# A change to a kernel

A Trainium2 kernel in raw Bass. Each change is traced through the code before it is run; then its result is given, and at the end why.

## The inputs

From the reference program:

~~~python
D_MODEL = 1024
BATCH = 1
SEQ = 1024
DEPTH = 1
CHUNK = 64
GMLP_BLOCK = 128
GMLP_WIDTH = D_MODEL
GMLP_GROUPS = 8
GMLP_GROUP_DIM = GMLP_WIDTH // GMLP_GROUPS
CONV_WIDTH = D_MODEL
CONV_K = 3
PEER_HEADS = 8
PEER_KEY_DIM = 256
PEER_HALF = PEER_KEY_DIM // 2
PEER_N_KEYS = 128
PEER_N_EXPERTS = PEER_N_KEYS * PEER_N_KEYS
PEER_TOPK = 16
PEER_TOKEN_BLOCK = 128
IN_COLS = 2 * GMLP_WIDTH + 3 * CONV_WIDTH + 2 * D_MODEL
DEEPNORM_ALPHA = (2.0 * DEPTH) ** 0.25
DEEPNORM_BETA = (8.0 * DEPTH) ** -0.25
LN_EPS = 1e-5
kernel_name = "hybrid_gmlp_shortconv_peer_deepnorm_adaln"
_drawn_inputs = setup_inputs
def setup_inputs(seed: int = 0) -> dict:
    key = jax.random.key(seed)
    ks = jax.random.split(key, 24)
    nrm = lambda k, shape, s: jax.random.normal(k, shape, jnp.float32) * s
    L, D = DEPTH, D_MODEL
    gate_bias = jnp.concatenate([jnp.zeros((2 * D,)), jnp.ones((D,))] * 2)
    return {
        "x": nrm(ks[0], (BATCH, SEQ, D), 1.0),
        "c": nrm(ks[1], (BATCH, D), 1.0),
        "w_cond": nrm(ks[2], (L, D, 6 * D), 0.5 * D ** -0.5),
        "b_cond": gate_bias[None] + nrm(ks[3], (L, 6 * D), 0.02),
        "w_in": nrm(ks[4], (L, D, IN_COLS), D ** -0.5),
        "gmlp_ln_g": 1.0 + nrm(ks[5], (L, GMLP_WIDTH), 0.05),
        "gmlp_ln_b": nrm(ks[6], (L, GMLP_WIDTH), 0.02),
        "w_spatial": nrm(ks[7], (L, GMLP_GROUPS, GMLP_BLOCK, GMLP_BLOCK), GMLP_BLOCK ** -0.5),
        "b_spatial": 1.0 + nrm(ks[8], (L, GMLP_GROUPS, GMLP_BLOCK), 0.1),
        "conv_w": nrm(ks[9], (L, CONV_K, CONV_WIDTH), CONV_K ** -0.5),
        "p_a": nrm(ks[10], (L, GMLP_WIDTH, D), DEEPNORM_BETA * GMLP_WIDTH ** -0.5),
        "p_b": nrm(ks[11], (L, CONV_WIDTH, D), DEEPNORM_BETA * CONV_WIDTH ** -0.5),
        "w_o": nrm(ks[12], (L, D, D), DEEPNORM_BETA * D ** -0.5),
        "ln1_g": 1.0 + nrm(ks[13], (L, D), 0.05),
        "ln1_b": nrm(ks[14], (L, D), 0.02),
        "w_q_peer": nrm(ks[15], (L, D, PEER_HEADS * PEER_KEY_DIM), D ** -0.5),
        "sub_keys": nrm(ks[16], (L, PEER_HEADS, 2, PEER_N_KEYS, PEER_HALF), PEER_HALF ** -0.5),
        "expert_u": nrm(ks[17], (L, PEER_N_EXPERTS, D), D ** -0.5),
        "expert_v": nrm(ks[18], (L, PEER_N_EXPERTS, D), DEEPNORM_BETA),
        "ln2_g": 1.0 + nrm(ks[19], (L, D), 0.05),
        "ln2_b": nrm(ks[20], (L, D), 0.02),
    }
def setup_inputs(seed=0):
    import zlib
    import numpy as np
    out = dict(_drawn_inputs(seed))
    spreads = {}
    factors = {'gmlp_ln_b': 4.299, 'ln2_b': 2.951}
    for name, (base, spread) in spreads.items():
        noise = np.random.default_rng([zlib.crc32(name.encode()), seed]).standard_normal(out[name].shape)
        drawn = base * np.exp(spread * noise) if base else spread * noise
        out[name] = __import__('jax').numpy.asarray(drawn.astype(out[name].dtype))
    for name, factor in factors.items():
        out[name] = (out[name] * factor).astype(out[name].dtype)
    return out
~~~

## The kernel

This version passes the check below. Parts that the changes do not touch are left out, as marked.

~~~python
from contextlib import ExitStack
import numpy as np
import concourse.bass as bass
from concourse import mybir
ALU = mybir.AluOpType
ACT = mybir.ActivationFunctionType
F32 = mybir.dt.float32
F16 = mybir.dt.float16
U32 = mybir.dt.uint32
I32 = mybir.dt.int32
AX_X = mybir.AxisListType.X
P = 128
D = 1024
S = 1024
KD = D // P
NB = S // P
GROUPS = 8
HEADS = 8
NKEYS = 128
TOPK = 16
HT = 512
UC = 256
# ... lines 23 to 25 left out
AS = 16.0
DESCALE = 1.0 / (WS * AS)
# ... lines 28 to 33 left out
U_U = U_CONV + N_CONV
U_MERGE = U_U + N_U
U_O = U_MERGE + N_MERGE
U_Q = U_O + N_O
NGRP = 32
NSP = 2
# ... lines 40 to 46 stand in the diff
N_HEAD = 2 * HEADS
EARLY = (N_HEAD + N_TAIL + N_SPREAD + N_POST) // 2
U_VE = U_POST + N_POST
U_LATE = U_VE + 2 * EARLY
T_V = 0
T_CONV = T_V + 8 * N_V
# ... lines 53 to 55 left out
T_Q = T_O + 8 * N_O
T_TAIL = T_Q + 12 * HEADS
T_SPREAD = T_TAIL + 4 * N_TAIL
T_POST = T_SPREAD + 4 * N_SPREAD
T_LATE = T_POST + 4 * N_POST
U_LAST = U_LATE + 2 + 4 * (NGRP - 1 - EARLY)
COND1 = 2 * D // UC
A_HT = COND1
A_COND2 = A_HT + 16
A_MIX = NCOND + 16
A_H2T = A_MIX + 16
A_IDX = A_H2T + 16
A_END = A_IDX + 6
# ... lines 69 to 75 stand in the diff
LATE_AHEAD = 12
END_ORDER = [*range(DB, NB), *range(DB)]
E_CONV = 1
E_U = E_CONV + 8
E_MERGE = E_U + 4
E_END = E_MERGE + 8
def trunk_layer(nc, x, c_col, w_cond, b_cond, w_front, ln_g, ln_b, w_spat, b_spat, conv_w,
                ln1_g, ln1_b, keys_t, u_units, u_rows, expert_v, v_rows, ln2_g, ln2_b, out):
    with ExitStack() as ctx:
        def sb(name, shape, dt=F32):
            return ctx.enter_context(nc.sbuf_tensor(name, shape, dt))
        def sem(name):
            return ctx.enter_context(nc.semaphore(name))
# ... lines 89 to 96 left out
        par = sb("par", [P, 3, D])
        ring = sb("ring", [P, 4, HT])
        ident = sb("ident", [P, P])
        iota_i = sb("iota_i", [P, P], I32)
        iota_f = sb("iota_f", [P, TOPK])
        cw = sb("cw", [P, KD, 3])
        ccol = sb("ccol", [P, KD])
        cth = sb("cth", [P, KD])
        cols = sb("cols", [P, 4, KD])
        stats = sb("stats", [P, NB, 4, 6])
        mv = sb("mv", [P, NB, 2])
        vare = sb("vare", [P, NB])
        std = sb("std", [P, NB])
        rstd = sb("rstd", [P, NB])
# ... lines 111 to 117 stand in the diff
            return v.bitcast(dt) if dt != F32 else v
        def v3(ap, a):
            return ap.rearrange("p (a b) -> p a b", a=a)
        xt = v3(view(R1, 0, 8192), NB)
        ya_hi = v3(view(R1, 0, 4096, F16), KD)
        ya_lo = v3(view(R1, 4096, 4096, F16), KD)
        yb_hi = v3(view(R2, 0, 4096, F16), KD)
        yb_lo = v3(view(R2, 4096, 4096, F16), KD)
        x2 = v3(view(R2, 0, 8192), NB)
        mod = view(R3, 0, 6144)
        crep = v3(view(R3, 6144, 1024), KD)
# ... lines 129 to 157 left out
        i1_all = view(R3, 10244, 1024).rearrange("p (b h k) -> p b h k", b=NB, h=HEADS)
        i2_all = view(R3, 11268, 1024).rearrange("p (b h k) -> p b h k", b=NB, h=HEADS)
        s_all = view(R3, 12292, 1024).rearrange("p (b h k) -> p b h k", b=NB, h=HEADS)
# ... lines 161 to 164 left out
        oh_keys = view(R3, 3328, 4 * 512, F16).rearrange("p (r c k t) -> p r c k t", r=4, c=2, t=4)
        oh_gate = view(R3, 5376, 4 * 512, F16).rearrange("p (r c k t) -> p r c k t", r=4, c=2, t=4)
        gbuf = [view(*at, 4096).rearrange("p (k t) -> p k t", t=32) for at in ((R2, 0), (R3, 7424))]
        h2_sp = v3(view(R2, 6144, 2048), NSP)
        rows = [par[:, 0, :], par[:, 1, :], par[:, 2, :], view(R3, 12800, 1024)]
        idx_sp = view(R3, 13824, SLOTS, U32)
        gate_sp = view(R3, 13824 + SLOTS, SLOTS)
# ... lines 172 to 178 left out
        psU = [ctx.enter_context(nc.psum_tensor(f"psU{i}", [P, 512], F32)) for i in range(4)]
        psX = [ctx.enter_context(nc.psum_tensor(f"psX{i}", [P, 512], F32)) for i in range(4)]
# ... lines 181 to 195 left out
        a_stored = [sem(f"a_stored{r}") for r in range(4)]
# ... lines 197 to 209 left out
        rows_in = sem("rows_in")
        slots_ready = sem("slots_ready")
        h2_ready = sem("h2_ready")
        idx_step = sem("idx_step")
        row_in = [sem(f"row_in{i}") for i in range(4)]
        row_used = sem("row_used")
# ... lines 216 to 222 left out
        tile_ready = sem("tile_ready")
# ... lines 224 to 234 left out
        gate_ready = sem("gate_ready")
        oh_keys_ready = sem("oh_keys_ready")
        oh_ready = sem("oh_ready")
        g_ready = sem("g_ready")
        g_free = sem("g_free")
# ... lines 240 to 246 left out
        def wait(eng, s, value):
            if not isinstance(value, int) or value > 0:
                eng.wait_ge(s, value)
# ... lines 250 to 252 left out
        def _(sp):
# ... lines 254 to 256 left out
            sp.dma_start(xt, x.rearrange("(b p) d -> p b d", p=P)).then_inc(x_in, 16)
# ... lines 258 to 269 left out
            sp.dma_start(par[:, 0, :], ln_g.partition_broadcast(P)).then_inc(consts_in, 16)
            sp.dma_start(par[:, 1, :], ln_b.partition_broadcast(P)).then_inc(consts_in, 16)
# ... lines 272 to 290 left out
            sp.wait_ge(tile_ready, T_O - 4)
            sp.wait_ge(mod_stored, 16)
            sp.dma_start(par[:, 0, :], mod_dram[0, 2 * D:3 * D].partition_broadcast(P)).then_inc(par_in, 16)
            sp.dma_start(x2, x.rearrange("(b p) d -> p b d", p=P)).then_inc(x2_in, 16)
            sp.dma_start(par[:, 1, :], ln1_g.partition_broadcast(P)).then_inc(par_in, 16)
            sp.dma_start(par[:, 2, :], ln1_b.partition_broadcast(P)).then_inc(par_in, 16)
            load_pairs(U_O + 2, U_O + 4)
            def load_u(n, e, p):
                sp.wait_ge(lo_done, n - 1)
                sp.dma_start(stage[:, p, :], u_units[e]).then_inc(stage_in[p], 16)
            def load_v(n, g, half):
                sp.wait_ge(lo_done, n - 1)
                sp.dma_start(stage[:, half, :].rearrange("p (j d) -> p j d", j=4),
                             expert_v[g][:, :, half * HT:half * HT + HT]).then_inc(stage_in[half], 16)
# ... lines 305 to 310 left out
            load_u(U_Q + 1, 0, 1)
            sp.wait_ge(x1_ready, 1)
            sp.dma_start(keys_sb, keys_t).then_inc(keys_in, 16)
            def load_head_pair(i, first):
                for q in range(2):
                    if first + q:
                        sp.wait_ge(lo_done, i * 6 + (U_Q + 3 * q - 1))
                        sp.dma_start(stage[:, q, :], front_units(i * 2 + (U_Q + q))).then_inc(stage_in[q], 16)
                    for e in range(2):
                        if first + q + e:
                            load_u(i * 6 + (U_Q + 3 * q + 1 + e), i * 4 + (2 * q + e), (q + 1 + e) % 2)
            load_head_pair(0, 0)
            with sp.Fori(1, HEADS // 2) as i:
                load_head_pair(i, 1)
            for k in range(N_TAIL + 3):
                load_u(U_TAIL + k, N_HEAD + k, k % 2)
            sp.wait_ge(sc_ready, 4 * HEADS)
            for k in range(2):
                sp.dma_start(par[:, k, :], mod_dram[0, (3 + k) * D:(4 + k) * D].partition_broadcast(P)).then_inc(rows_in, 16)
            def spread_unit(b4, n, load):
                for b in range(2):
                    sp.wait_ge(g_free, b4 * 8 + 8 * (b + 1))
                    sp.dma_start(g_dram[:, :, b4 + b, :].rearrange("g p n -> p g n"),
                                 gbuf[b].rearrange("p (g j) t -> p g (j t)", g=NGRP)).then_inc(g_stored[b], 16)
                load(n)
            with sp.Fori(0, N_SPREAD // 2 - 1) as i:
# ... lines 337 to 350 stand in the diff
                sp.wait_ge(a_stored[r], 16 * 2 * EARLY)
            def next_early(c):
                sp.wait_ge(a_free, c + 1)
                sp.dma_start(A_t, a_dram[c + 1]).then_inc(a_in, 16)
                sp.wait_ge(g_used, c + 1)
                load_gates(c + 1)
                load_v(c * 2 + (U_VE + 3), c + 1, 1)
            with sp.Fori(0, EARLY - 2) as c:
                next_early(c)
                load_v(c * 2 + (U_VE + 4), c + 2, 0)
            next_early(EARLY - 2)
            load_u(U_LATE, 2 * EARLY, 0)
# ... lines 363 to 374 left out
            sp.wait_ge(a_free, NGRP)
# ... lines 376 to 378 left out
            for n, b in enumerate(END_ORDER):
                sp.wait_ge(y_ready, n + 1)
                sp.dma_start(out[b * P:(b + 1) * P, :], xt[:, b, :]).then_inc(out_stored, 16)
            sp.wait_ge(out_stored, 16 * NB)
        @block.gpsimd
        def _(pool):
# ... lines 385 to 392 left out
            def store_acts(t, g, half):
                for r in range(4):
                    pool.wait_ge(tile_free, t + (r + 1))
                    pool.dma_start(a_dram[g, :, 2 * half + r // 2, (r % 2) * HD:(r % 2 + 1) * HD],
                                   ring[:, r, 0:HD]).then_inc(a_stored[r], 16)
            with pool.Fori(0, HEADS) as h:
                for half in range(2):
                    store_acts(h * 12 + (T_Q + 4 * half + 4), h, half)
# ... lines 401 to 451 stand in the diff
                pool.wait_ge(pool_step, n + 1)
                pool.tensor_tensor(xt[:, b, :], xt[:, b, :], par_end[:, 2, :], ALU.add).then_inc(y_ready, 1)
        @block.scalar
        def _(act):
            def make_hi(p, pair):
                act.wait_ge(stage_in[p], pair * 16 + 16 * (COND1 // 2 + 1))
                nc.scalar.activation(w_hi[:, p, :], stage[:, p, :], ACT.Copy, scale=WS).then_inc(hi_done, 1)
            def evacuate(t, dst, src, func=ACT.Copy, scale=DESCALE):
                act.wait_ge(tile_ready, t + 1)
                nc.scalar.activation(dst, src, func, scale=scale).then_inc(tile_free, 1)
            def root(k, blocks=slice(0, NB)):
# ... lines 463 to 469 left out
            def h_hi_tiles(first, done):
                for a in range(16):
                    k, half = a % 8, a // 8
                    act.wait_ge(aux_free, first + a + 1)
# ... lines 474 to 513 left out
            def early_acts(t, e):
                for r in range(4):
                    wait(act, a_stored[r], e * 16)
                    evacuate(t + r, ring[:, r, 0:HD], psU[r][:, 0:HD], ACT.Gelu_apprx_tanh)
            def heads(i):
                for q in range(2):
# ... lines 520 to 523 left out
                    wait(act, sc_ready, i * 8 + 4 * (q - 1))
                    feature_unit(t, qb[q])
                    next_hi(0)
                    wait(act, sc_used, i * 2 + (q - 1))
                    for b in range(4):
                        act.wait_ge(sc_ready, i * 8 + (4 * q + b + 1))
                        nc.scalar.activation(sc[q][:, 2 * b:2 * b + 2, :, :].rearrange("p b h k -> p (b h k)"),
                                             psX[b][:, :], ACT.Copy).then_inc(sc_free, 1)
# ... lines 532 to 535 left out
            with act.Fori(1, HEADS // 2) as i:
                heads(i)
            for k in range(2):
                early_acts(T_TAIL + 4 * k, N_HEAD + k)
                make_hi(k, (U_TAIL + 2) // 2)
            act.wait_ge(s_shift, 1)
            s_flat = s_all.rearrange("p b h k -> p (b h k)")
            nc.scalar.activation(s_flat, s_flat, ACT.Exp).then_inc(s_exp, 1)
            for k in range(2, N_TAIL):
                early_acts(T_TAIL + 4 * k, N_HEAD + k)
                make_hi(k % 2, (U_TAIL + k + 2) // 2)
            def collect(i):
# ... lines 548 to 555 stand in the diff
                        for q in range(4):
                            act.wait_ge(g_ready, i * 32 + (16 * u + 4 * r + q + 1))
                            at = 16 * (r % 2) + 4 * q
# ... lines 559 to 574 stand in the diff
                    make_hi(half, pair)
                gelu_dots(c, m, k)
            def late_acts(t, g, pair):
                act.wait_ge(a_free, g)
                for half in range(2):
                    for j in range(2):
                        for r in range(2):
# ... lines 582 to 588 stand in the diff
            late_acts(T_LATE, EARLY, (U_LATE + 2) // 2)
            with act.Fori(0, NGRP - 1 - EARLY) as i:
                late_acts(i * 8 + (T_LATE + 8), i + (EARLY + 1), i * 2 + (U_LATE + 4) // 2)
                after_v(i + EARLY, i * 2 + (U_LATE + 6) // 2, i * 2 * K_LATE + (LAG + 2 * S_LATE + K_LATE), K_LATE)
            for n, b in enumerate(END_ORDER):
                root(5 + n, slice(b, b + 1))
        @block.vector
        def _(dve):
# ... lines 597 to 599 left out
            def step(ins):
                count[0] += 1
                return ins.then_inc(dve_step, 1)
            def settle():
                dve.wait_ge(dve_step, base[0] + count[0])
# ... lines 605 to 613 left out
            def make_lo(n, p):
                dve.wait_ge(hi_done, n + 1)
                V.scalar_tensor_tensor(w_lo[:, p, :], stage[:, p, :], WS, w_hi[:, p, :],
                                       ALU.mult, ALU.subtract).then_inc(lo_done, 1)
            def split(hi, lo, src, scale, done):
                step(V.tensor_scalar(hi, src, scale, None, ALU.mult))
                settle()
                V.scalar_tensor_tensor(lo, src, scale, hi, ALU.mult, ALU.subtract).then_inc(done, 1)
# ... lines 622 to 627 left out
            def aggregate(blocks, parts):
# ... lines 629 to 631 left out
                at = slice(blocks[0], blocks[-1] + 1)
                V.tensor_scalar(vare[:, at], mv[:, at, 1], EPS, None, ALU.add).then_inc(var_ready, 1)
            def normalise(k, dst, src, done, blocks=range(NB)):
                dve.wait_ge(std_ready, k + 1)
                at = slice(blocks[0], blocks[-1] + 1)
                step(V.reciprocal(rstd[:, at], std[:, at]))
                settle()
                for b in blocks:
                    ins = V.tensor_scalar(dst[:, b, :], src[:, b, :], mv[:, b, 0:1], rstd[:, b:b + 1],
# ... lines 641 to 643 left out
                    else:
                        ins.then_inc(done, 1)
            def row(ap, blocks=NB):
                return ap.unsqueeze(1).to_broadcast([P, blocks, ap.shape[1]])
            def split_h(first, before, shift, scale):
                for a in range(16 + 2):
                    if a < 16:
                        k = a % 8
                        dve.wait_ge(aux_ready, first + a + 1)
                        wait(dve, h_split, before + a - 3 if a >= 4 else 0)
                        V.tensor_scalar(ring[:, a % 4, :], psX[a % 4][:, :], cols[:, scale, k:k + 1],
                                        cols[:, shift, k:k + 1], ALU.mult, ALU.add).then_inc(aux_free, 1)
                    if a >= 2:
                        k, half = (a - 2) % 8, (a - 2) // 8
                        dve.wait_ge(th_ready, before + a - 1)
                        at = slice(half * HT, (half + 1) * HT)
                        V.tensor_tensor(h_lo[:, k, at], ring[:, (a - 2) % 4, :], h_hi[:, k, at],
                                        ALU.subtract).then_inc(h_split, 1)
# ... lines 662 to 671 left out
            def cond_rows(u, a):
                dve.wait_ge(aux_ready, a + 1)
                part = mod[:, u * UC:(u + 1) * UC]
                V.tensor_tensor(part, psX[a % 4][:, 0:UC], part, ALU.add).then_inc(aux_free, 1)
# ... lines 676 to 683 left out
            V.tensor_copy(crep, cth[:, :].unsqueeze(2).to_broadcast([P, KD, P])).then_inc(crep_ready, 1)
# ... lines 685 to 707 left out
            V.tensor_tensor(xt, xt, row(par[:, 1, :]), ALU.add).then_inc(norm_ready, 1)
            columns(2, 3)
            def conv(i):
                for q in range(2):
# ... lines 712 to 718 left out
                    V.tensor_tensor(evAd, evAd, evB, ALU.mult).then_inc(ev_free, 1)
# ... lines 720 to 738 left out
            for a in range(16):
                g, half = a // 2, a % 2
                dve.wait_ge(aux_ready, A_MIX + a + 1)
                V.tensor_tensor(mixb[:, g, half * HT:(half + 1) * HT].rearrange("p (n i) -> p n i", n=4),
                                psX[a % 4][:, :].rearrange("p (n i) -> p n i", n=4),
                                bs_b[:, g:g + 1, :].to_broadcast([P, 4, P]), ALU.add).then_inc(aux_free, 1)
# ... lines 745 to 752 left out
            def merge(i):
# ... lines 754 to 759 left out
                V.scalar_tensor_tensor(evAd, evB, 1.0, evAd, ALU.add, ALU.mult).then_inc(ev_free, 1)
# ... lines 761 to 772 left out
            for u in range(N_O):
                make_lo(U_O + u + 2, u % 2)
                dve.wait_ge(tile_free, T_O + 8 * (u + 1))
                at = slice(u * UC, (u + 1) * UC)
# ... lines 777 to 787 left out
            for k, blocks in enumerate(halves):
# ... lines 789 to 794 left out
                else:
                    V.tensor_tensor(part, part, row(par[:, 2, :], 4), ALU.add).then_inc(x1_ready, 1)
# ... lines 797 to 821 left out
            def rank(i):
                for q in range(2):
# ... lines 824 to 837 left out
                    def slot(dst):
# ... lines 839 to 858 left out
            repeat(0, HEADS // 2, 264, rank)
            s3 = s_all.rearrange("p b h k -> p (b h) k")
            rows3 = [P, NB * HEADS, TOPK]
            step(V.tensor_copy(rsum, s3[:, :, 0]))
            settle()
            V.tensor_tensor(s3, s3, rsum.unsqueeze(2).to_broadcast(rows3), ALU.subtract).then_inc(s_shift, 1)
            for k in range(2):
                make_lo(U_TAIL + 2 + k, k)
            dve.wait_ge(s_exp, 1)
            step(V.tensor_reduce(rsum, s3, AX_X, ALU.add))
            settle()
# ... lines 870 to 876 stand in the diff
            for b in range(NSP):
                step(V.scalar_tensor_tensor(by_slot(weight_sp)[:, b], i1_all[:, DB + b], float(NKEYS),
                                            i2_all[:, DB + b], ALU.mult, ALU.add))
                step(V.tensor_copy(by_slot(gate_sp)[:, b], s_all[:, DB + b]))
            settle()
            V.tensor_copy(idx_sp, weight_sp[:, :]).then_inc(slots_ready, 1)
            dve.wait_ge(rows_in, 32)
            step(V.tensor_scalar(par[:, 1, :], par[:, 1, :], 1.0, None, ALU.add))
            for b in range(NSP):
                step(V.tensor_scalar(h2_sp[:, b, :], xt[:, DB + b, :], mv[:, DB + b, 0:1],
                                     rstd[:, DB + b:DB + b + 1], ALU.subtract, ALU.mult))
            settle()
# ... lines 889 to 894 stand in the diff
                at = slice(half * HT, (half + 1) * HT)
                dve.wait_ge(aux_ready, A_IDX + a + 1)
                if kind < 2:
                    V.tensor_copy(keys_t16[:, kind, at], psX[a % 4][:, :]).then_inc(aux_free, 1)
                else:
                    V.tensor_scalar(g_t[:, at], psX[a % 4][:, :], GS, None, ALU.mult).then_inc(aux_free, 1)
            dve.wait_ge(aux_free, A_END)
            step(V.tensor_copy(gates16[:, 0, :], g_t))
# ... lines 903 to 908 stand in the diff
                    return at.unsqueeze(2).to_broadcast([P, 2, P, 4])
                def gate(u, q):
                    dve.wait_ge(oh_keys_ready, i * 32 + (16 * u + q + 1))
                    both = oh_keys[:, q % 4, 1:2, :, :].to_broadcast([P, 2, P, 4])
                    V.tensor_tensor(oh_gate[:, q % 4, :, :, :], both, tokens(gates16, u, q), ALU.mult).then_inc(oh_ready, 1)
                for u in range(2):
                    for q in range(16):
                        if q == 4:
                            make_lo(i * 2 + (U_SPREAD + u + 1), (u + 1) % 2)
                        wait(dve, g_ready, i * 32 + (16 * u + q - 3))
                        keys = iota_k4.unsqueeze(1).to_broadcast([P, 2, P, 4])
                        V.tensor_tensor(oh_keys[:, q % 4, :, :, :], keys, tokens(keys_t16, u, q),
# ... lines 921 to 924 left out
            onehots(0)
            with dve.Fori(1, N_SPREAD // 2) as i:
                onehots(i)
            make_lo(U_POST + 1, 1)
            dve.wait_ge(g_ready, DT // 4)
# ... lines 930 to 936 stand in the diff
                V.scalar_tensor_tensor(rows[buf], rows[buf], 1.0, h2_sp[:, sc_ % NSP, :], ALU.mult, ALU.mult,
                                       accum_out=dots[:, j:j + 1]).then_inc(row_used, 1)
            def v_row(slot, m, sc_, r):
                buf, n = r
                dve.wait_ge(row_in[buf], n)
                dve.wait_ge(row_used, m - 1)
                dst = acc[:, DB + sc_ % NSP, :]
                w = weight_sp[:, slot:slot + 1] if isinstance(slot, int) else weight_sp[:, bass.ds(slot, 1)]
                V.scalar_tensor_tensor(dst, rows[buf], w, dst, ALU.mult, ALU.add).then_inc(row_used, 1)
            def weigh(n, slots, k):
                dve.wait_ge(gelu_ready, n)
                V.scalar_tensor_tensor(weight_sp[:, slots], dots[:, 0:k], WS * AS, gate_sp[:, slots],
                                       ALU.mult, ALU.mult).then_inc(weight_ready, 1)
            def sparse(i, c, k, sections, s0):
                def at(a, const):
# ... lines 952 to 954 left out
                def op(kind, j):
                    m = m0 + j + (k if kind is v_row else 0)
                    buffer = (m % 4, at(per * 4, 16 * (m // 4 + 1)))
                    first = () if j else (lambda: dve.wait_ge(weight_ready, at(sections, c + 1)),)
                    def run():
                        for f in first:
                            f()
                        if kind is u_row:
                            u_row(j, None, s0 + LAG + j, buffer)
                        else:
                            v_row(at(k * sections, s0 + j), at(per, m), s0 + j, buffer)
                    return run
                def end():
                    where = s0 + LAG
                    weigh(at(sections, c + 2), slice(where, where + k) if i is None else
                          bass.ds(at(k * sections, where), k), k)
                return [op(u_row, j) for j in range(k)] + [op(v_row, j) for j in range(k)], end
# ... lines 972 to 977 stand in the diff
                    if j == 0:
                        dve.wait_ge(g_in, g * 16 + 16)
                    a = A_t[:, j, :].rearrange("p (n t) -> p n t", n=DT // 32)
                    ins = V.scalar_tensor_tensor(a, a, AS, G_t[:, :, j, :], ALU.mult, ALU.mult)
                    if j < 3:
                        step(ins)
                    else:
                        ins.then_inc(g_used, 1)
                def hi():
                    dve.wait_ge(g_used, g + 1)
                    settle()
                    step(V.tensor_scalar(c_hi[p], A_t, 1.0, None, ALU.mult))
                def lo():
                    settle()
                    V.tensor_tensor(c_lo[p], A_t, c_hi[p], ALU.subtract).then_inc(a_free, 1)
                return [lambda j=j: product(j) for j in range(4)] + [hi, lo]
            def gather_out(c, n, between=()):
                between = list(between)
                count_ = len(between)
                for half in range(2):
                    for b in range(DB):
                        dve.wait_ge(v_ready, c * VT + (DB * half + b + 1))
                        dst = acc[:, b, half * HT:(half + 1) * HT]
                        V.tensor_tensor(dst, psX[(DB * half + b) % 4][:, :], dst, ALU.add).then_inc(v_free, 1)
# ... lines 1002 to 1011 left out
            def early(i, p):
# ... lines 1013 to 1016 left out
                first = pieces[0]
                pieces[0] = lambda: (start(), first())
                ops, end = sparse(i, p, K_EARLY, 2, p * K_EARLY)
                gather_out(g, i * 4 + (U_VE + 2 + 2 * p), mixed(pieces, ops))
                end()
# ... lines 1022 to 1028 stand in the diff
            repeat(0, (EARLY - 1) // 2, 8, early_pair)
            ops, end = sparse(None, EARLY - 1, K_GAP, 1, S_GAP)
            gather_out(EARLY - 1, U_LATE, ops[:12])
            for op in ops[12:]:
                op()
            end()
            for p in range(2):
                make_lo(U_LATE + 2 + p, p)
# ... lines 1037 to 1053 left out
            dve.wait_ge(tile_free, T_LATE + 8 * (NGRP - EARLY))
# ... lines 1055 to 1066 left out
            dve.wait_ge(weight_ready, NGRP)
            last_rows = list(range(LAG))
            for half in range(2):
                for b in range(DB):
                    t = DB * half + b
                    dve.wait_ge(v_ready, VT * (NGRP - 1) + t + 1)
                    dst = acc[:, b, half * HT:(half + 1) * HT]
                    V.tensor_tensor(dst, psX[t % 4][:, :], dst, ALU.add).then_inc(v_free, 1)
                    if half == 0:
# ... lines 1076 to 1079 left out
                        if b == DB - 1:
                            dve.wait_ge(row_used, 2 * SLOTS)
                            for n in range(NSP):
                                close(n, DB + n)
                                if n:
                                    finish(n - 1, DB + n - 1)
                    else:
                        dve.wait_ge(v_free, VT * (NGRP - 1) + t + 1)
                        close(NSP + b, b)
                        finish(NSP + b - 1, b - 1 if b else NB - 1)
            finish(NB - 1, DB - 1)
        @block.tensor
        def _(pe):
            mm = nc.tensor.matmul
# ... lines 1094 to 1105 stand in the diff
            def feature_unit(n, p, t, hi, lo, between=None, tokens=HT):
                pe.wait_ge(lo_done, n + 1)
                w = w_unit(p, UC)
                for j in range(2):
                    for half in range(2):
                        r = 2 * j + half
                        wait(pe, tile_free, t + (r - 3))
# ... lines 1113 to 1121 stand in the diff
                pe.wait_ge(lo_done, n + 1)
                w = w_unit(p, UC)
                for b in range(NB):
                    wait(pe, tile_free, t + (b - 3))
                    product(psU[b % 4][:, 0:UC],
                            [lambda k, s=s: (hi, lo)[s][:, k, b * P:(b + 1) * P] for s in range(2)],
                            [lambda k, s=s: w[s][:, k, :] for s in range(2)],
                            range(KD)).then_inc(tile_ready, 1)
            def transposes(first, src, half):
                for k in range(KD):
                    ps = aux_tile(first + 8 * half + k)
                    for b in range(4):
                        ins = nc.tensor.transpose(ps[:, b * P:(b + 1) * P], src[:, 4 * half + b, k * P:(k + 1) * P],
                                                  ident[:, :])
                    ins.then_inc(aux_ready, 1)
            def cond_unit(w, a):
                w = w.rearrange("p (k n) -> p k n", k=KD)
                ps = aux_tile(a)
                for k in range(KD):
                    ins = mm(ps[:, 0:UC], crep[:, k, :], w[:, k, :], start=(k == 0), stop=(k == KD - 1))
                ins.then_inc(aux_ready, 1)
# ... lines 1143 to 1161 left out
            for a in range(16):
                g, half = a // 2, a % 2
                ps = aux_tile(A_MIX + a)
                for b in range(4):
                    ins = mm(ps[:, b * P:(b + 1) * P], xt[:, 4 * half + b, g * P:(g + 1) * P], ws_t[:, g, :],
                             start=True, stop=True)
                ins.then_inc(aux_ready, 1)
# ... lines 1169 to 1183 left out
            def heads(i):
                for q in range(2):
# ... lines 1186 to 1188 left out
                    for b2 in range(4):
                        wait(pe, sc_free, i * 8 + (4 * (q - 1) + b2 + 1))
                        for m in range(4):
                            b, half = 2 * b2 + m // 2, m % 2
                            keys = keys_sb[:, bass.ds(i * 4 + (2 * q + half), 1), :].rearrange("p a k -> p (a k)")
                            ins = mm(psX[b2][:, m * P:(m + 1) * P], qb[q][:, half, b * P:(b + 1) * P], keys,
                                     start=True, stop=True)
                        ins.then_inc(sc_ready, 1)
                    for e in range(2):
                        expert_unit(n + (1 + e), (q + 1 + e) % 2, t + (4 + 4 * e))
# ... lines 1199 to 1205 stand in the diff
            for a in range(6):
                kind, half = a // 2, a % 2
                ps = aux_tile(A_IDX + a)
                src = (i1_all, i2_all, s_all)[kind].rearrange("p b h k -> p b (h k)")
# ... lines 1210 to 1235 stand in the diff
                for half in range(2):
                    pe.wait_ge(lo_done, n + (half + 1))
                    w = w_unit(half, HT)
                    for b in range(DB):
                        t = DB * half + b
                        if not (first and t < 4):
                            pe.wait_ge(v_free, c * VT + (t - 3))
                        product(psX[t % 4][:, :],
# ... lines 1244 to 1305 left out
~~~

## The check

Each version is built for the chip and then run in the instruction-level simulator with its race detector on. The run must end, and the outputs must be finite and agree with the reference within bounds. A version can fail by a data race, a semaphore race, a deadlock, NaN or inf, wrong values, a read of memory that it has not written, or a refusal by the build. The simulator fills memory that was never written with NaN and refuses most reads of bytes that still belong to an earlier tile.

## Change 1, to the kernel above

~~~diff
--- before.py
+++ after.py
@@ -40,7 +40,7 @@
 DB = NB - NSP
 DT = DB * P
 HD = DT // 2
-N_TAIL, N_SPREAD, N_POST = 4, DT // 64, 2
+N_TAIL, N_SPREAD, N_POST = 6, DT // 64, 4
 U_TAIL = U_Q + 3 * HEADS
 U_SPREAD = U_TAIL + N_TAIL
 U_POST = U_SPREAD + N_SPREAD
@@ -69,7 +69,7 @@
 VT = 2 * DB
 SLOTS = NSP * HEADS * TOPK
 LAG = 16
-K_EARLY, K_LATE = 4, 12
+K_EARLY, K_LATE = 5, 12
 K_GAP = SLOTS - LAG - (EARLY - 1) * K_EARLY - (NGRP - 1 - EARLY) * K_LATE
 S_GAP = (EARLY - 1) * K_EARLY
 S_LATE = S_GAP + K_GAP
@@ -111,7 +111,7 @@
         unread = sb("unread", [P, 1])
         dots = sb("dots", [P, LAG])
         weight_sp = sb("weight_sp", [P, SLOTS])
-        idx_now = sb("idx_now", [P, 2 * K_LATE + LAG], U32)
+        idx_now = sb("idx_now", [P, 2, max(K_LATE, K_GAP) + LAG], U32)
         carrier = sb("carrier", [P, 2])
         def view(region, at, n, dt=F32):
             v = region[:, at:at + n]
@@ -337,14 +337,16 @@
                 for u in range(2):
                     spread_unit(i * 4 + 2 * u, i * 2 + (U_SPREAD + 3 + u),
                                 lambda n: load_u(n, i * 2 + (N_HEAD + N_TAIL + 3 + u), (1 + u) % 2))
-            spread_unit(2 * N_SPREAD - 4, U_VE - 1, lambda n: load_u(n, 2 * EARLY - 1, 1))
-            spread_unit(2 * N_SPREAD - 2, U_VE, lambda n: load_v(n, 0, 0))
+            spread_unit(2 * N_SPREAD - 4, U_VE - 3, lambda n: load_u(n, 2 * EARLY - 3, 1))
+            spread_unit(2 * N_SPREAD - 2, U_VE - 2, lambda n: load_u(n, 2 * EARLY - 2, 0))
             for b in range(2):
                 sp.wait_ge(g_stored[b], 16 * N_SPREAD)
             for r in range(4):
                 sp.wait_ge(a_stored[r], 16 * 2)
             sp.dma_start(A_t, a_dram[0]).then_inc(a_in, 16)
             load_gates(0)
+            load_u(U_VE - 1, 2 * EARLY - 1, 1)
+            load_v(U_VE, 0, 0)
             load_v(U_VE + 1, 0, 1)
             load_v(U_VE + 2, 1, 0)
             for r in range(4):
@@ -401,51 +403,51 @@
             with pool.Fori(0, (N_TAIL + N_SPREAD) // 2) as i:
                 for half in range(2):
                     store_acts(i * 8 + (T_TAIL + 4 * half), i + HEADS, half)
-            def window(n, slot, size):
-                pool.tensor_copy(idx_now[:, 0:size], idx_sp[:, slot]).then_inc(idx_step, 1)
+            def window(n, p, slot, size, used):
+                wait(pool, row_used, used)
+                pool.tensor_copy(idx_now[:, p, 0:size], idx_sp[:, slot]).then_inc(idx_step, 1)
                 pool.wait_ge(idx_step, n)
                 if not isinstance(n, int) or n > 1:
                     pool.wait_ge(window_set, n - 1)
                 pool.tensor_tensor(carrier[:, 0:1], ident[:, 0:1], ident[:, 0:1], ALU.add).then_inc(window_set, 1)
-            def gather(table, at, m, r, first=False):
+            def gather(table, p, at, m, r, first=False):
                 if not first:
                     pool.wait_ge(row_used, m - 3)
                     if not isinstance(m, int) or m > 4:
                         pool.wait_ge(carried, m - 4)
                     pool.tensor_tensor(carrier[:, 1:2], ident[:, 0:1], ident[:, 0:1], ALU.add).then_inc(carried, 1)
                 pool.indirect_dma_start(rows[r], None, table,
-                                        bass.IndirectOffsetOnAxis(ap=idx_now[:, at:at + 1], axis=0)).then_inc(row_in[r], 16)
-            def section(k, m, mc, at):
+                                        bass.IndirectOffsetOnAxis(ap=idx_now[:, p, at:at + 1], axis=0)).then_inc(row_in[r], 16)
+            def section(k, c, p, slot, m, mc, before):
+                window(c + 2, p, slot, k + LAG, m - before)
                 for j in range(k):
-                    gather(u_rows, at + LAG + j, m + j, (mc + j) % 4)
+                    gather(u_rows, p, LAG + j, m + j, (mc + j) % 4)
                 for j in range(k):
-                    gather(v_rows, at + j, m + (k + j), (mc + k + j) % 4)
+                    gather(v_rows, p, j, m + (k + j), (mc + k + j) % 4)
             pool.wait_ge(slots_ready, 1)
             pool.wait_ge(h2_ready, 1)
-            window(1, slice(0, LAG), LAG)
+            window(1, 1, slice(0, LAG), LAG, 0)
             for j in range(LAG):
-                gather(u_rows, j, j, j % 4, j < 4)
+                gather(u_rows, 1, j, j, j % 4, j < 4)
             for g in range(EARLY - N_POST // 2, EARLY):
                 for half in range(2):
                     store_acts(T_POST + 8 * (g - EARLY + N_POST // 2) + 4 * half, g, half)
             with pool.Fori(0, (EARLY - 1) // 2) as i:
-                pool.wait_ge(row_used, i * 4 * K_EARLY + LAG)
-                window(i + 2, bass.ds(i * 2 * K_EARLY, 2 * K_EARLY + LAG), 2 * K_EARLY + LAG)
                 for k in range(2):
-                    section(K_EARLY, i * 4 * K_EARLY + (LAG + 2 * K_EARLY * k), LAG + 2 * K_EARLY * k, k * K_EARLY)
-            pool.wait_ge(row_used, LAG + 2 * S_GAP)
-            window(2 + (EARLY - 1) // 2, slice(S_GAP, S_GAP + K_GAP + LAG), K_GAP + LAG)
-            section(K_GAP, LAG + 2 * S_GAP, LAG + 2 * S_GAP, 0)
+                    mc = LAG + 2 * K_EARLY * k
+                    section(K_EARLY, i * 2 + k, k, bass.ds(i * 2 * K_EARLY + K_EARLY * k, K_EARLY + LAG),
+                            i * 4 * K_EARLY + mc, mc, LAG)
+            mc = LAG + 2 * S_GAP
+            section(K_GAP, EARLY - 1, (EARLY - 1) % 2, slice(S_GAP, S_GAP + K_GAP + LAG), mc, mc, 2 * K_EARLY)
             with pool.Fori(0, (NGRP - 1 - EARLY) // 2) as i:
-                pool.wait_ge(row_used, i * 4 * K_LATE + (LAG + 2 * S_LATE))
-                window(i + (3 + (EARLY - 1) // 2), bass.ds(i * 2 * K_LATE + S_LATE, 2 * K_LATE + LAG), 2 * K_LATE + LAG)
                 for k in range(2):
                     mc = LAG + 2 * S_LATE + 2 * K_LATE * k
-                    section(K_LATE, i * 4 * K_LATE + mc, mc, k * K_LATE)
-            pool.wait_ge(row_used, 2 * SLOTS - LAG)
-            window(3 + (EARLY - 1) // 2 + (NGRP - 1 - EARLY) // 2, slice(SLOTS - LAG, SLOTS), LAG)
+                    section(K_LATE, i * 2 + (EARLY + k), (EARLY + k) % 2,
+                            bass.ds(i * 2 * K_LATE + (S_LATE + K_LATE * k), K_LATE + LAG),
+                            i * 4 * K_LATE + mc, mc, 2 * K_GAP if K_GAP < K_LATE else 2 * K_LATE)
+            window(NGRP + 1, (NGRP - 1) % 2, slice(SLOTS - LAG, SLOTS), LAG, 2 * SLOTS - LAG - 2 * K_LATE)
             for j in range(LAG):
-                gather(v_rows, j, 2 * SLOTS - LAG + j, j % 4)
+                gather(v_rows, (NGRP - 1) % 2, j, 2 * SLOTS - LAG + j, j % 4)
             for n, b in enumerate(END_ORDER):
                 pool.wait_ge(y_norm, n + 1)
                 pool.tensor_tensor(xt[:, b, :], xt[:, b, :], par_end[:, 1, :], ALU.mult).then_inc(pool_step, 1)
@@ -548,8 +550,6 @@
                 for u in range(2):
                     e = i * 2 + (N_HEAD + N_TAIL + u)
                     for r in range(4):
-                        wait(act, a_stored[r], e * 16)
-                        evacuate(i * 8 + (T_SPREAD + 4 * u + r), ring[:, r, 0:HD], psU[r][:, 0:HD], ACT.Gelu_apprx_tanh)
                         b = r // 2
                         if r % 2 == 0:
                             wait(act, g_stored[b], i * 32 + 16 * u)
@@ -559,16 +559,20 @@
                             nc.scalar.activation(gbuf[b][:, :, at:at + 4],
                                                  psX[q][:, :].rearrange("p (t k) -> p k t", t=4),
                                                  ACT.Copy, scale=1.0 / GS).then_inc(g_free, 1)
+                        wait(act, a_stored[r], e * 16)
+                        evacuate(i * 8 + (T_SPREAD + 4 * u + r), ring[:, r, 0:HD], psU[r][:, 0:HD], ACT.Gelu_apprx_tanh)
                     make_hi(u, i + (U_SPREAD + 2) // 2)
             collect(0)
             with act.Fori(1, N_SPREAD // 2) as i:
                 collect(i)
-            for k in range(N_POST):
-                early_acts(T_POST + 4 * k, N_HEAD + N_TAIL + N_SPREAD + k)
-                make_hi(k, (U_POST + 2) // 2)
             def gelu_dots(n, m, k):
                 act.wait_ge(row_used, m)
                 nc.scalar.activation(dots[:, 0:k], dots[:, 0:k], ACT.Gelu_apprx_tanh).then_inc(gelu_ready, 1)
+            for k in range(N_POST):
+                early_acts(T_POST + 4 * k, N_HEAD + N_TAIL + N_SPREAD + k)
+                make_hi(k % 2, (U_POST + 2 + k) // 2)
+                if k == 1:
+                    gelu_dots(0, LAG, LAG)
             def after_v(c, pair, m, k):
                 for half in range(2):
                     act.wait_ge(v_ready, c * VT + DB * (half + 1))
@@ -582,7 +586,6 @@
                             evacuate(t + (4 * half + 2 * j + r), A_t[:, 2 * half + j, r * HD:(r + 1) * HD],
                                      psU[2 * j + r][:, 0:HD], ACT.Gelu_apprx_tanh)
                     make_hi(half, pair)
-            gelu_dots(0, LAG, LAG)
             with act.Fori(0, EARLY - 1) as c:
                 after_v(c, c + (U_VE + 2) // 2, c * 2 * K_EARLY + (LAG + K_EARLY), K_EARLY)
             after_v(EARLY - 1, U_LATE // 2, LAG + 2 * S_GAP + K_GAP, K_GAP)
@@ -870,7 +873,7 @@
             step(V.reciprocal(rinv, rsum))
             settle()
             V.tensor_tensor(s3, s3, rinv.unsqueeze(2).to_broadcast(rows3), ALU.mult).then_inc(gate_ready, 1)
-            make_lo(U_SPREAD, 0)
+            make_lo(U_TAIL + 4, 0)
             dve.wait_ge(gate_ready, 1)
             def by_slot(ap):
                 return ap.rearrange("p (h k b) -> p b h k", h=HEADS, b=NSP)
@@ -889,6 +892,7 @@
             step(V.tensor_tensor(h2_sp, h2_sp, row(par[:, 1, :], NSP), ALU.mult))
             settle()
             V.tensor_tensor(h2_sp, h2_sp, row(par[:, 0, :], NSP), ALU.add).then_inc(h2_ready, 1)
+            make_lo(U_TAIL + 5, 1)
             step(V.tensor_copy(iota_k4, iota_i[:, :].unsqueeze(2).to_broadcast([P, P, 4])))
             for a in range(6):
                 kind, half = a // 2, a % 2
@@ -903,6 +907,7 @@
             settle()
             step(V.tensor_tensor(gates16[:, 1, :], g_t, gates16[:, 0, :], ALU.subtract))
             settle()
+            make_lo(U_SPREAD, 0)
             def onehots(i):
                 def tokens(src, u, q):
                     at = src[:, :, bass.ds(i * 128 + (64 * u + 4 * q), 4)]
@@ -930,7 +935,7 @@
             dve.wait_ge(g_stored[1], 16 * N_SPREAD)
             step(V.memset(R3[:, 4 * DT:4 * DT + NB * D], 0.0))
             settle()
-            make_lo(U_VE, 0)
+            make_lo(U_POST + 2, 0)
             def u_row(j, m, sc_, r):
                 buf, n = r
                 dve.wait_ge(row_in[buf], n)
@@ -972,6 +977,7 @@
             dve.wait_ge(h2_ready, 1)
             for j in range(LAG):
                 u_row(j, None, j, (j % 4, 16 * (j // 4 + 1)))
+            make_lo(U_POST + 3, 1)
             weigh(1, slice(0, LAG), LAG)
             def coefficients(g, p):
                 def product(j):
@@ -1022,7 +1028,8 @@
             dve.wait_ge(a_in, 16)
             for piece in coefficients(0, 0):
                 piece()
-            make_lo(U_VE + 1, 1)
+            for p in range(2):
+                make_lo(U_VE + p, p)
             def early_pair(i):
                 for p in range(2):
                     early(i, p)
@@ -1094,12 +1101,14 @@
             def aux_tile(a):
                 wait(pe, aux_free, a - 3)
                 return psX[a % 4]
-            def product(ps, lhs, rhs, chunks):
+            def product(ps, lhs, rhs, chunks, between=None):
                 n = len(chunks)
                 for s, k in enumerate(chunks):
                     mm(ps, lhs[0](k), rhs[0](k), start=(s == 0), stop=False)
                     mm(ps, lhs[0](k), rhs[1](k), start=False, stop=False)
                     last = mm(ps, lhs[1](k), rhs[0](k), start=False, stop=(s == n - 1))
+                    if between:
+                        between(s)
                 return last
             def w_unit(p, columns):
                 return [w[:, p, :].rearrange("p (k n) -> p k n", n=columns) for w in (w_hi, w_lo)]
@@ -1113,9 +1122,7 @@
                         product(psU[r][:, 0:tokens],
                                 [lambda k, s=s: w[s][:, k, j * P:(j + 1) * P] for s in range(2)],
                                 [lambda k, s=s: (hi, lo)[s][:, k, half * tokens:(half + 1) * tokens] for s in range(2)],
-                                range(KD)).then_inc(tile_ready, 1)
-                        if between:
-                            between(r)
+                                range(KD), between and (lambda s, r=r: between(r, s))).then_inc(tile_ready, 1)
             def expert_unit(n, p, t, between=None):
                 feature_unit(n, p, t, h_hi, h_lo, between, HD)
             def token_unit(n, p, t, hi, lo):
@@ -1199,7 +1206,7 @@
             heads(0)
             with pe.Fori(1, HEADS // 2) as i:
                 heads(i)
-            for k in range(N_TAIL - 1):
+            for k in range(3):
                 expert_unit(U_TAIL + k, k % 2, T_TAIL + 4 * k)
             pe.wait_ge(gate_ready, 1)
             pe.wait_ge(sc_free, 4 * HEADS)
@@ -1210,26 +1217,29 @@
                 for b in range(4):
                     ins = nc.tensor.transpose(ps[:, b * P:(b + 1) * P], src[:, 4 * half + b, :], ident[:, :])
                 ins.then_inc(aux_ready, 1)
-            expert_unit(U_SPREAD - 1, 1, T_SPREAD - 4)
+            for k in range(3, N_TAIL):
+                expert_unit(U_TAIL + k, k % 2, T_TAIL + 4 * k)
             pe.wait_ge(aux_free, A_END)
             def spread(i):
                 for u in range(2):
-                    def gates(r):
-                        for q in range(4):
-                            at = 16 * u + 4 * r + q
-                            wait(pe, g_free, i * 32 + (at - 3))
-                            pe.wait_ge(oh_ready, i * 32 + (at + 1))
-                            for t in range(4):
-                                for c in range(2):
-                                    ins = mm(psX[q][:, t * P:(t + 1) * P], oh_keys[:, q, 0, :, t],
-                                             oh_gate[:, q, c, :, t], start=(c == 0), stop=(c == 1))
-                            ins.then_inc(g_ready, 1)
+                    def gates(r, s):
+                        if s % 2:
+                            return
+                        q = s // 2
+                        at = 16 * u + 4 * r + q
+                        wait(pe, g_free, i * 32 + (at - 3))
+                        pe.wait_ge(oh_ready, i * 32 + (at + 1))
+                        for t in range(4):
+                            for c in range(2):
+                                ins = mm(psX[q][:, t * P:(t + 1) * P], oh_keys[:, q, 0, :, t],
+                                         oh_gate[:, q, c, :, t], start=(c == 0), stop=(c == 1))
+                        ins.then_inc(g_ready, 1)
                     expert_unit(i * 2 + (U_SPREAD + u), u, i * 8 + (T_SPREAD + 4 * u), gates)
             spread(0)
             with pe.Fori(1, N_SPREAD // 2) as i:
                 spread(i)
             for k in range(N_POST):
-                expert_unit(U_POST + k, k, T_POST + 4 * k)
+                expert_unit(U_POST + k, k % 2, T_POST + 4 * k)
             pe.wait_ge(g_free, DT // 4)
             def expert_out(n, c, p, first=False):
                 pe.wait_ge(a_free, c + 1)
~~~

### Trace

1. The hunks in order.
- `N_TAIL` 4→6, `N_POST` 2→4: alters `EARLY`, `U_SPREAD`, `U_POST`, `U_VE`, all `T_*`.
- `K_EARLY` 4→5: alters `K_GAP`, `S_GAP`, `S_LATE`.
- `idx_now` gains a parity axis.
- SP: the last two `spread_unit` loads shift by two; `load_u(U_VE-1)` and `load_v(U_VE)` move behind `A_t` and `load_gates(0)`.
- Pool: one `window` per section, waiting on `row_used`; counts on `idx_step`, `window_set`.
- ACT: `evacuate` moves behind the `gbuf` copies; `gelu_dots(0)` moves into the post loop.
- DVE: four `make_lo` added.
- PE: gate matmuls (`psX`) interleave inside the `psU` group; tail and post counts.

2. Constants. DB=6, DT=768, N_SPREAD=12, EARLY=(16+6+12+4)/2=19, SLOTS=256. K_GAP=256−16−18·5−12·12=6, S_GAP=90, S_LATE=96. With T=U_TAIL: U_SPREAD=T+6, U_POST=T+18, U_VE=T+22. T shifts nothing and the additions are even, so buffer parity holds. `idx_now` is [P,2,28] uint32, 224 bytes against 160; growth is small.

3. Unit chain. SP tail loads T..T+8 (experts 16..24). The loop, i=0..4, loads U_SPREAD+3..+12 = T+9..T+18 (experts 25..34). Then T+19 (expert 35, buffer 1), T+20 (36, 0), T+21 (37, 1), T+22 (v, 0): contiguous. ACT `make_hi`: tail k=0..5 gives T+2..T+7, `collect` T+8..T+19, post k=0..3 gives T+20..T+23 with pair (U_POST+2+k)//2. DVE `make_lo`: T+2, T+3, T+4, T+5, T+6, `onehots` T+7..T+18, T+19, T+20, T+21, T+22, T+23. Each unit appears once, in order, with parity n−T.

4. Is `w_lo`/`w_hi` overwritten while PE reads? ACT issues `make_hi` for unit n+2 after evacuating all four tiles of unit n, each behind `tile_ready`. In `collect`, PE's gates for r=3 are issued before the last `psU` matmul (after s=6), and they do not read weights. `make_lo` waits on `hi_done, n+1`. Ordered.

5. Deadlock in the tail? `make_lo(T+4)` needs ACT k=2, which needs PE unit T+2; PE runs k=0..2 before `gate_ready`. `make_lo(T+5)` needs PE unit T+3, after the six transposes. Transposes use `aux_tile(A_IDX+a)`, waiting `aux_free, a-3`. For local a=4 this is A_IDX+1, which needs DVE's copy of local tile 0. DVE order: `make_lo(U_TAIL + 5, 1)` stands before `iota_k4` and before the `for a in range(6)` loop that increments `aux_free`.

6. Following this. DVE at `make_lo(T+5)` waits `hi_done >= T+6`, that is ACT's `make_hi` for unit T+5. The count convention: `make_lo(n)` waits n+1, and the first tail pair `make_lo(U_TAIL+2+k)` matches ACT's `make_hi(k,(U_TAIL+2)//2)` after `early_acts(T_TAIL+4k)`. So unit T+5 comes at ACT's k=3: `early_acts(T_TAIL+12)` then `make_hi(1,(U_TAIL+5)//2)`. `early_acts` evacuates with `act.wait_ge(tile_ready, t+1)`, t=T_TAIL+12, which is PE's `expert_unit(U_TAIL+3, 1, T_TAIL+12)`. PE issues that in `for k in range(3, N_TAIL)`, after all six transposes.

7. Does PE get through six transposes without DVE? `aux_free` before the DVE loop: `split_h` from A_H2T makes 16 increments, giving A_IDX=A_H2T+16, and `dve.wait_ge(aux_free, A_END)` with A_END=A_IDX+6 confirms six increments in the loop. PE waits: a=0: A_IDX−3, a=1: −2, a=2: −1, a=3: A_IDX, all met. a=4: `aux_free >= A_IDX+1`, met only by DVE's `tensor_copy(keys_t16...)`. The cycle reads: PE a=4 ← DVE copy ← DVE `make_lo(T+5)` ← ACT `make_hi` k=3 ← `tile_ready` T_TAIL+13..16 ← PE unit T+3 ← PE a=4.

8. Test of the `hi_done` offset, since the cycle rests on it. In the passing code, DVE had `make_lo(U_SPREAD,0)` = T+4 before the index loop, the next being `onehots` q=4, U_SPREAD+1 = T+5, after the loop; PE ran units T..T+2, transposes, then `expert_unit(U_SPREAD-1)` = T+3. There T+4 needs ACT k=2 (PE unit T+2, before transposes) and T+5 came after the loop, consistent with this offset. Could `hi_done` run one ahead? `make_hi` is the only printed incrementer, `make_lo(n,p)` reads `w_hi[:, p]` just written by it, and with a count one ahead the passing code would read `w_hi` unordered. Lines 520–523 and 532–535 (`next_hi`) are left out. The placement is checked against the diff: the hunk at 889 shows `h2_ready`, then `+make_lo(U_TAIL + 5, 1)`, then `iota_k4`, then `for a in range(6)`, whose body at 895 onward holds the `aux_free` increments. The PE loop at 1206–1212 uses `aux_tile(A_IDX + a)` for six tiles, and the PE queue holds at that wait. No other engine increments `aux_free` at this point. The cycle is closed on every schedule.

9. Is a race met before the stall? Changed code running earlier: the longer SP tail loop, guarded by `lo_done, n-1`; it stops at load T+7 (needs `lo_done` T+6), before `rows_in` is issued. DVE waits `rows_in, 32` before `h2_ready`. SP: `for k in range(N_TAIL+3)` loads to T+8, needing `lo_done >= T+7`, that is `make_lo(T+6)`, and only then issues the `par` loads that increment `rows_in`. DVE reaches `make_lo(T+4)` (`lo_done`=T+5), then `dve.wait_ge(rows_in, 32)`. SP load T+7 waits `lo_done >= T+6`, from `make_lo(T+5)`, which follows the `rows_in` wait. This is a tighter cycle, reached earlier than that of step 7: DVE waits for SP, SP waits for DVE. In the passing code the last load T+6 needed T+5, supplied by `make_lo(T+4)` ahead of the wait, which fits.

10. Pool before the stall: `store_acts` for tail units writes `a_dram` behind `tile_free`, with ACT waiting `a_stored[r], e*16` before reusing `ring`; ordered. The new `window` code lies behind `h2_ready`, never incremented.

11. Later places, briefly. Window counts: 1, then c+2 for c=0..30, then NGRP+1=33, contiguous. Late loop `before`=12 since K_GAP<K_LATE: the wait m−12 reaches or exceeds the end of section c−2. Early k=0, i=1: parity 0 was used up to m=26, wait is 36−16=20, so by that wait alone gathers 20..25 may still read `idx_now[:,0]`; but `row_used, m-3` of gather 35 (32) on the same queue covers them. Gate matmuls with `start=True` go to `psX`, other banks than `psU`, so the open group keeps its bits.

12. Forecast. Two wait cycles are certain: first DVE on `rows_in` against SP on `lo_done` T+6, and behind it PE on `aux_free` A_IDX+1 against `make_lo(U_TAIL + 5, 1)`. No race precedes them in the printed lines. The run should stop in deadlock.

Verdict before the run: it deadlocks (chance of passing: 3 in 100).

### Result

The version deadlocked.

~~~text
DeadlockException: Deadlock detected!
simulate(): machine quiescent with 34 timeline(s) still parked — deadlock:
  core 0 I-11133: parked on SemWait { wait: SyncWait { sync_type: semaphore, id: 154, ant_name: Some("aux_free"), wait_mode: sem_ge_imm, wait_value: Some(73), wait_reg: None }, receive_overhead_ns: 29 }
  core 0 I-14801: parked on SemWait { wait: SyncWait { sync_type: semaphore, id: 152, ant_name: Some("tile_free"), wait_mode: sem_ge_reg, wait_value: None, wait_reg: Some("Pool_tmp_642") }, receive_overhead_ns: 8 }
  core 0 I-2517: parked on SemWait { wait: SyncWait { sync_type: semaphore, id: 151, ant_name: Some("tile_ready"), wait_mode: sem_ge_imm, wait_value: Some(301), wait_reg: None }, receive_overhead_ns: 8 }
[cut]
~~~

## Trying a fix

Steps 7 and 9 found it. `aux_free` 73 is step 7's A_IDX+1 (72+1); `tile_ready` 301 fits step 6's T_TAIL+13. The message is cut before any `rows_in` or `lo_done` line. Both cycles need opening: the row loads and `make_lo(U_TAIL + 5, 1)` must move.

~~~diff
--- before.py
+++ after.py
@@ -323,9 +323,11 @@
             with sp.Fori(1, HEADS // 2) as i:
                 load_head_pair(i, 1)
-            for k in range(N_TAIL + 3):
+            for k in range(N_TAIL + 1):
                 load_u(U_TAIL + k, N_HEAD + k, k % 2)
             sp.wait_ge(sc_ready, 4 * HEADS)
             for k in range(2):
                 sp.dma_start(par[:, k, :], mod_dram[0, (3 + k) * D:(4 + k) * D].partition_broadcast(P)).then_inc(rows_in, 16)
+            for k in range(N_TAIL + 1, N_TAIL + 3):
+                load_u(U_TAIL + k, N_HEAD + k, k % 2)
             def spread_unit(b4, n, load):
                 for b in range(2):
@@ -893,5 +895,4 @@
             settle()
             V.tensor_tensor(h2_sp, h2_sp, row(par[:, 0, :], NSP), ALU.add).then_inc(h2_ready, 1)
-            make_lo(U_TAIL + 5, 1)
             step(V.tensor_copy(iota_k4, iota_i[:, :].unsqueeze(2).to_broadcast([P, P, 4])))
             for a in range(6):
@@ -908,4 +909,5 @@
             step(V.tensor_tensor(gates16[:, 1, :], g_t, gates16[:, 0, :], ALU.subtract))
             settle()
+            make_lo(U_TAIL + 5, 1)
             make_lo(U_SPREAD, 0)
             def onehots(i):
~~~

The row loads now follow unit T+6, whose load needs only `make_lo(U_TAIL + 4, 0)`. The six transposes drain before DVE waits for unit T+5, so PE can run unit T+3. Unit order, parity and SBUF size stay as they were. The risk is a second fault behind the stall, in the post units, the per-section index windows or left-out lines that depend on `K_EARLY`; the printed counts there agree, so passing is more likely than not. Chance of passing: 77 in 100.

The patched version passed the check.

The run confirms that the patched order ends with right values in the simulator; it was not run on a chip. The patch cures both cycles. It gives up the early place of `make_lo(U_TAIL + 5, 1)`, and loads T+7 and T+8 now follow the `sc_ready` wait. Reading `aux_free` 73 as 72+1 rests on `NCOND`, which is left out, and reading `tile_ready` 301 as T_TAIL+13 rests on unit counts that are left out too. Both waits would be parked under either cycle, so the message does not tell the two apart, and the patch opens both at once. "must move" is too strong: the `rows_in` wait, with the work that reads those rows, could move behind `make_lo(U_SPREAD, 0)` instead of the row loads; that was not run.

## Why change 1 failed

An engine stays at an unmet wait, so no increment that the wait needs may depend on work behind that wait; the rule comes from the code. With `N_TAIL` at 4 the last load before the row loads needed only `make_lo(U_SPREAD, 0)`, ahead of the `rows_in` wait. At 6 the load of T+7 needs `make_lo(U_TAIL + 5, 1)`, behind it. A chip would hang too (not run): the Trainium skill, "Debugging Trainium Hangs", names unsatisfiable semaphore waits as a cause of hangs.

The trace in hindsight. The forecast was right. Step 9 decided it; steps 5 to 7 found the second cycle, and the patched version has neither. Step 1 is wrong that all `T_*` change: `T_SPREAD`, `T_POST` and `T_LATE` do, while `T_TAIL` and those before it do not. Step 2 holds: T does not depend on the changed constants, `U_SPREAD` moves by 2 and `U_VE` by 4, and parity is kept. Step 8 left `next_hi` unseen and leaned on comparison with the passing code. The parked `aux_free` and `tile_ready` waits do not contradict its `hi_done` offset, but they do not test it, since DVE stops before `make_lo(U_TAIL + 5, 1)`. The new `window` code of step 11 stands unchanged in the patched version, so the race detector accepts it; that settles nothing about the chip.

To carry over. When a constant lengthens a load loop or a `make_lo`-style pipeline step is inserted in raw Bass, take each wait that now stands ahead of an increment on the same engine and follow its producer across the engines. The chain must not lead back to work queued behind that wait, including DMAs issued after the lengthened loop.
